# Prompt attention: compressed-block scores of a head group computed together in PSUM bank 3, once per group

A Trainium2 kernel in raw Bass, reviewed for correctness before it was run.

## The reference

~~~python
import jax
import jax.numpy as jnp
from jax import lax
import numpy as np
D_MODEL = 1024
BATCH = 1
SEQ = 1024
DEPTH = 1
DEC_BATCH = 8
DEC_SEQ = 1
PAST_LEN = 2048
PAGE_SIZE = 128
HEAD_DIM = 64
RET_WIDTH = D_MODEL // 2
RET_HEADS = RET_WIDTH // HEAD_DIM
NSA_WIDTH = D_MODEL - RET_WIDTH
NSA_HEADS = NSA_WIDTH // HEAD_DIM
NSA_KV_HEADS = 2
NSA_GROUP = NSA_HEADS // NSA_KV_HEADS
KV_WIDTH = NSA_KV_HEADS * HEAD_DIM
MIX_WIDTH = RET_WIDTH + NSA_WIDTH
N_BRANCH = 3
IN_SPLITS = (RET_WIDTH, RET_WIDTH, RET_WIDTH, RET_WIDTH, NSA_WIDTH,
             KV_WIDTH, KV_WIDTH, KV_WIDTH, KV_WIDTH, KV_WIDTH, KV_WIDTH,
             NSA_HEADS * N_BRANCH)
IN_WIDTH = 4 * RET_WIDTH + NSA_WIDTH + 6 * KV_WIDTH + NSA_HEADS * N_BRANCH
D_FF = 4 * D_MODEL
CMP_BLOCK = 64
CMP_HIDDEN = HEAD_DIM
N_SELECT = 16
WINDOW = 512
Q_BLOCK = 128
RET_CHUNK = 128
ROPE_BASE = 10000.0
EPS = 1e-6
NEG = -1e30
SCALE = HEAD_DIM ** -0.5
kernel_name = 'hymba_retnet_nsa_step'
def rmsnorm(x, w):
    xf = x.astype(jnp.float32)
    y = xf * lax.rsqrt(jnp.mean(xf * xf, axis=-1, keepdims=True) + EPS)
    return (y * w).astype(x.dtype)
def rope(x, pos):
    half = HEAD_DIM // 2
    inv = ROPE_BASE ** (-jnp.arange(half, dtype=jnp.float32) / half)
    ang = pos.astype(jnp.float32)[:, None] * inv
    cos, sin = jnp.cos(ang)[:, None, :], jnp.sin(ang)[:, None, :]
    x1, x2 = x[..., :half].astype(jnp.float32), x[..., half:].astype(jnp.float32)
    return jnp.concatenate([x1 * cos - x2 * sin, x1 * sin + x2 * cos], -1).astype(x.dtype)
def mix_inputs(x, pos, ln_w, w_in):
    B, T, _ = x.shape
    h = rmsnorm(x, ln_w)
    parts = jnp.split(h @ w_in, np.cumsum(IN_SPLITS)[:-1].tolist(), axis=-1)
    rq, rk, rv, rg, nq, ck, cv, sk, sv, wk, wv, gt = parts
    rq = rope(rq.reshape(B, T, RET_HEADS, HEAD_DIM), pos)
    rk = rope(rk.reshape(B, T, RET_HEADS, HEAD_DIM), pos) * SCALE
    rv = rv.reshape(B, T, RET_HEADS, HEAD_DIM)
    nq = nq.reshape(B, T, NSA_KV_HEADS, NSA_GROUP, HEAD_DIM)
    kv = [t.reshape(B, T, NSA_KV_HEADS, HEAD_DIM) for t in (ck, cv, sk, sv, wk, wv)]
    gates = jax.nn.sigmoid(gt.astype(jnp.float32)).reshape(
        B, T, NSA_KV_HEADS, NSA_GROUP, N_BRANCH).astype(x.dtype)
    return (rq, rk, rv, rg, nq, gates, kv[0], kv[1], kv[2], kv[3], kv[4], kv[5])
def retention_chunkwise(q, k, v, s0, chunk):
    B, T, H, d = q.shape
    n = T // chunk
    lg = jnp.log1p(-jnp.exp2(-5.0 - jnp.arange(H, dtype=jnp.float32)))
    i = jnp.arange(chunk, dtype=jnp.float32)
    diff = i[:, None] - i[None, :]
    inner = jnp.where(diff >= 0, jnp.exp(lg[:, None, None] * jnp.maximum(diff, 0.0)), 0.0)
    q_dec = jnp.exp(lg[None, :] * (i[:, None] + 1.0))[None, :, :, None]
    k_dec = jnp.exp(lg[None, :] * (chunk - 1.0 - i[:, None]))[None, :, :, None]
    c_dec = jnp.exp(lg * chunk)[None, :, None, None]
    def blocks(t):
        return t.astype(jnp.float32).reshape(B, n, chunk, H, d).swapaxes(0, 1)
    def step(s, xs):
        qc, kc, vc = xs
        a = jnp.einsum('bihd,bjhd->bhij', qc, kc) * inner
        o = jnp.einsum('bhij,bjhd->bihd', a, vc) + jnp.einsum('bihd,bhde->bihe', qc, s) * q_dec
        s = s * c_dec + jnp.einsum('bjhd,bjhe->bhde', kc * k_dec, vc)
        return s, o
    s, o = lax.scan(step, s0.astype(jnp.float32), (blocks(q), blocks(k), blocks(v)))
    return o.swapaxes(0, 1).reshape(B, T, H, d).astype(q.dtype), s.astype(s0.dtype)
def retention_out(o, g, gn_w):
    B, T, H, d = o.shape
    of = o.astype(jnp.float32)
    mu = jnp.mean(of, -1, keepdims=True)
    var = jnp.mean(jnp.square(of - mu), -1, keepdims=True)
    y = ((of - mu) * lax.rsqrt(var + EPS)).reshape(B, T, H * d) * gn_w
    return (jax.nn.silu(g.astype(jnp.float32)) * y).astype(o.dtype)
def compress(rows, pos_emb, w1, w2):
    B, T, G, d = rows.shape
    nb = T // CMP_BLOCK
    blk = rows[:, :nb * CMP_BLOCK].reshape(B, nb, CMP_BLOCK, G, d) + pos_emb[:, None, :]
    h = jax.nn.gelu(jnp.einsum('bnlgd,ldf->bngf', blk, w1))
    return jnp.einsum('bngf,fd->bngd', h, w2)
def cmp_attend(q, kc, vc, pos_q):
    nb = kc.shape[1]
    s = jnp.einsum('bqgrd,bngd->bqgrn', q, kc).astype(jnp.float32) * SCALE
    valid = ((jnp.arange(nb) + 1) * CMP_BLOCK - 1)[None, :] <= pos_q[:, None]
    vm = valid[None, :, None, None, :]
    p = jnp.where(vm, jax.nn.softmax(jnp.where(vm, s, NEG), axis=-1), 0.0)
    o = jnp.einsum('bqgrn,bngd->bqgrd', p.astype(vc.dtype), vc)
    return o, p
def select_blocks(p, pos_q):
    nb = p.shape[-1]
    imp = jnp.sum(p, axis=3)
    cur = (pos_q // CMP_BLOCK).astype(jnp.int32)
    cand = jnp.arange(nb)[None, :] < cur[:, None]
    imp = jnp.where(cand[None, :, None, :], imp, -1.0)
    val, idx = lax.top_k(imp, min(N_SELECT - 1, nb))
    cur_b = jnp.broadcast_to(cur[None, :, None, None], idx.shape[:-1] + (1,))
    idx = jnp.concatenate([cur_b, idx.astype(jnp.int32)], -1)
    ok = jnp.concatenate([jnp.ones(cur_b.shape, dtype=bool), val >= 0.0], -1)
    return idx, ok
def sel_attend(q, kg, vg, pos_q, tok, ok):
    s = jnp.einsum('...qgrd,...qgskd->...qgrsk', q, kg).astype(jnp.float32) * SCALE
    mask = jnp.expand_dims(ok[..., None] & (tok <= pos_q[:, None, None, None]), -3)
    s = jnp.where(mask, s, NEG)
    p = jax.nn.softmax(s.reshape(s.shape[:-2] + (-1,)), axis=-1).reshape(s.shape)
    return jnp.einsum('...qgrsk,...qgskd->...qgrd', p.astype(vg.dtype), vg)
def sel_prompt(q, k_rows, v_rows, idx, ok):
    B, T, G, R, d = q.shape
    nq = T // Q_BLOCK
    S = idx.shape[-1]
    g_ix = jnp.arange(G)[None, :, None, None]
    offs = jnp.arange(CMP_BLOCK, dtype=jnp.int32)
    def one(args):
        i, qi, ii, oi = args
        b = i // nq
        pos_q = (i % nq) * Q_BLOCK + jnp.arange(Q_BLOCK, dtype=jnp.int32)
        tok = ii[..., None] * CMP_BLOCK + offs
        kb = k_rows[b][tok, g_ix]
        vb = v_rows[b][tok, g_ix]
        return sel_attend(qi, kb, vb, pos_q, tok, oi)
    out = lax.map(one, (jnp.arange(B * nq), q.reshape(B * nq, Q_BLOCK, G, R, d),
                        idx.reshape(B * nq, Q_BLOCK, G, S), ok.reshape(B * nq, Q_BLOCK, G, S)))
    return out.reshape(B, T, G, R, d)
def sel_sample(q, pool_k, pool_v, page_table, new_k, new_v, idx, ok, pos_q):
    DB, Qn, G, _ = new_k.shape
    past_len = page_table.shape[1] * PAGE_SIZE
    tok = idx[..., None] * CMP_BLOCK + jnp.arange(CMP_BLOCK, dtype=jnp.int32)
    b_ix = jnp.arange(DB)[:, None, None, None, None]
    g_ix = jnp.arange(G)[None, None, :, None, None]
    tp = jnp.minimum(tok, past_len - 1)
    phys = page_table[b_ix, tp // PAGE_SIZE]
    tn = jnp.clip(tok - past_len, 0, Qn - 1)
    is_past = (tok < past_len)[..., None]
    kg = jnp.where(is_past, pool_k[phys, tp % PAGE_SIZE, g_ix], new_k[b_ix, tn, g_ix])
    vg = jnp.where(is_past, pool_v[phys, tp % PAGE_SIZE, g_ix], new_v[b_ix, tn, g_ix])
    return sel_attend(q, kg, vg, pos_q, tok, ok)
def window_attend(q, k, v, pos_q, pos_k):
    s = jnp.einsum('...qgrd,...kgd->...qgrk', q, k).astype(jnp.float32) * SCALE
    dpos = pos_q[..., :, None] - pos_k[..., None, :]
    mask = (dpos >= 0) & (dpos < WINDOW) & (pos_k[..., None, :] >= 0)
    s = jnp.where(mask[..., :, None, None, :], s, NEG)
    p = jax.nn.softmax(s, axis=-1)
    return jnp.einsum('...qgrk,...kgd->...qgrd', p.astype(v.dtype), v)
def window_prompt(q, k, v):
    B, T, G, R, d = q.shape
    nq = T // Q_BLOCK
    nw = WINDOW // Q_BLOCK
    kl = (nw + 1) * Q_BLOCK
    bi = jnp.arange(nq)[:, None] + jnp.arange(nw + 1)[None, :]
    pos_q = jnp.arange(T, dtype=jnp.int32).reshape(nq, Q_BLOCK)
    pos_k = (jnp.arange(nq, dtype=jnp.int32)[:, None] - nw) * Q_BLOCK + jnp.arange(kl, dtype=jnp.int32)[None, :]
    def band(r):
        rp = jnp.pad(r, ((nw * Q_BLOCK, 0), (0, 0), (0, 0))).reshape(nq + nw, Q_BLOCK, G, d)
        return rp[bi].reshape(nq, kl, G, d)
    def one(args):
        qs, ks, vs = args
        return window_attend(qs.reshape(nq, Q_BLOCK, G, R, d), band(ks), band(vs), pos_q, pos_k)
    return lax.map(one, (q, k, v)).reshape(B, T, G, R, d)
def window_sample(q, buf_k, buf_v, new_k, new_v, pos_q, past_len):
    wb = buf_k.shape[1]
    qn = new_k.shape[1]
    k = jnp.concatenate([buf_k, new_k], 1)
    v = jnp.concatenate([buf_v, new_v], 1)
    pos_k = jnp.concatenate([past_len - wb + jnp.arange(wb, dtype=jnp.int32),
                             past_len + jnp.arange(qn, dtype=jnp.int32)])
    return window_attend(q, k, v, pos_q, pos_k), k[:, -wb:], v[:, -wb:]
def gather_pages(pool, page_table):
    DB, NP = page_table.shape
    return pool[page_table].reshape(DB, NP * PAGE_SIZE, NSA_KV_HEADS, HEAD_DIM)
def nsa_combine(gates, o_cmp, o_sel, o_win):
    B, T = o_cmp.shape[:2]
    o = gates[..., 0:1] * o_cmp + gates[..., 1:2] * o_sel + gates[..., 2:3] * o_win
    return o.reshape(B, T, NSA_WIDTH)
def finish(x, ret_y, nsa_y, w_o, ln_post_mix, ln_pre_ffn, w_up, w_down, ln_post_ffn):
    mix = jnp.concatenate([ret_y, nsa_y], -1) @ w_o
    h = x + rmsnorm(mix, ln_post_mix)
    f = jnp.square(jax.nn.relu(rmsnorm(h, ln_pre_ffn) @ w_up)) @ w_down
    return h + rmsnorm(f, ln_post_ffn)
def setup_inputs(seed: int = 0) -> dict:
    key = jax.random.key(seed)
    ks = jax.random.split(key, 32)
    f32 = jnp.float32
    n_pages = PAST_LEN // PAGE_SIZE
    n_phys = (DEC_BATCH * n_pages * 5) // 4
    win_len = min(WINDOW, PAST_LEN)
    def nrm(k, shape, s):
        return jax.random.normal(k, shape, f32) * s
    def gain(k, n):
        return 1.0 + 0.05 * jax.random.normal(k, (DEPTH, n), f32)
    page_table = jax.random.permutation(ks[0], n_phys)[:DEC_BATCH * n_pages].reshape(
        DEC_BATCH, n_pages).astype(jnp.int32)
    pool = (DEPTH, n_phys, PAGE_SIZE, NSA_KV_HEADS, HEAD_DIM)
    wbuf = (DEPTH, DEC_BATCH, win_len, NSA_KV_HEADS, HEAD_DIM)
    return {
        'x_prompt': nrm(ks[1], (BATCH, SEQ, D_MODEL), 1.0),
        'x_sample': nrm(ks[2], (DEC_BATCH, DEC_SEQ, D_MODEL), 1.0),
        'state_ret': nrm(ks[3], (DEPTH, DEC_BATCH, RET_HEADS, HEAD_DIM, HEAD_DIM), 1.0),
        'cache_cmp_k': nrm(ks[4], pool, 1.0),
        'cache_cmp_v': nrm(ks[5], pool, 1.0),
        'cache_sel_k': nrm(ks[6], pool, 1.0),
        'cache_sel_v': nrm(ks[7], pool, 1.0),
        'cache_win_k': nrm(ks[8], wbuf, 1.0),
        'cache_win_v': nrm(ks[9], wbuf, 1.0),
        'page_table': page_table,
        'ln_pre_mix': gain(ks[10], D_MODEL),
        'w_in': nrm(ks[11], (DEPTH, D_MODEL, IN_WIDTH), D_MODEL ** -0.5),
        'ret_gn_w': gain(ks[12], RET_WIDTH),
        'cmp_pos_k': nrm(ks[13], (DEPTH, CMP_BLOCK, HEAD_DIM), 0.1),
        'cmp_w1_k': nrm(ks[14], (DEPTH, CMP_BLOCK, HEAD_DIM, CMP_HIDDEN), (CMP_BLOCK * HEAD_DIM) ** -0.5),
        'cmp_w2_k': nrm(ks[15], (DEPTH, CMP_HIDDEN, HEAD_DIM), CMP_HIDDEN ** -0.5),
        'cmp_pos_v': nrm(ks[16], (DEPTH, CMP_BLOCK, HEAD_DIM), 0.1),
        'cmp_w1_v': nrm(ks[17], (DEPTH, CMP_BLOCK, HEAD_DIM, CMP_HIDDEN), (CMP_BLOCK * HEAD_DIM) ** -0.5),
        'cmp_w2_v': nrm(ks[18], (DEPTH, CMP_HIDDEN, HEAD_DIM), CMP_HIDDEN ** -0.5),
        'w_o': nrm(ks[19], (DEPTH, MIX_WIDTH, D_MODEL), MIX_WIDTH ** -0.5),
        'ln_post_mix': gain(ks[20], D_MODEL),
        'ln_pre_ffn': gain(ks[21], D_MODEL),
        'w_up': nrm(ks[22], (DEPTH, D_MODEL, D_FF), D_MODEL ** -0.5),
        'w_down': nrm(ks[23], (DEPTH, D_FF, D_MODEL), D_FF ** -0.5),
        'ln_post_ffn': gain(ks[24], D_MODEL),
    }
def reference(x_prompt, x_sample, state_ret, cache_cmp_k, cache_cmp_v, cache_sel_k, cache_sel_v,
              cache_win_k, cache_win_v, page_table, ln_pre_mix, w_in, ret_gn_w,
              cmp_pos_k, cmp_w1_k, cmp_w2_k, cmp_pos_v, cmp_w1_v, cmp_w2_v,
              w_o, ln_post_mix, ln_pre_ffn, w_up, w_down, ln_post_ffn):
    B, T, _ = x_prompt.shape
    DB, Tn, _ = x_sample.shape
    past_len = page_table.shape[1] * PAGE_SIZE
    pos_p = jnp.arange(T, dtype=jnp.int32)
    pos_s = past_len + jnp.arange(Tn, dtype=jnp.int32)
    win_p = min(WINDOW, T)
    xp, xs = x_prompt, x_sample
    rs_p, ck_p, cv_p, sk_p, sv_p, wk_p, wv_p = [], [], [], [], [], [], []
    rs_s, ck_s, cv_s, sk_s, sv_s, wk_s, wv_s = [], [], [], [], [], [], []
    for l in range(DEPTH):
        tail = (w_o[l], ln_post_mix[l], ln_pre_ffn[l], w_up[l], w_down[l], ln_post_ffn[l])
        rq, rk, rv, rg, nq, gates, ck, cv, sk, sv, wk, wv = mix_inputs(xp, pos_p, ln_pre_mix[l], w_in[l])
        s0 = jnp.zeros((B, RET_HEADS, HEAD_DIM, HEAD_DIM), xp.dtype)
        ro, rs = retention_chunkwise(rq, rk, rv, s0, min(RET_CHUNK, T))
        kc = compress(ck, cmp_pos_k[l], cmp_w1_k[l], cmp_w2_k[l])
        vc = compress(cv, cmp_pos_v[l], cmp_w1_v[l], cmp_w2_v[l])
        o_cmp, p = cmp_attend(nq, kc, vc, pos_p)
        idx, ok = select_blocks(p, pos_p)
        o_sel = sel_prompt(nq, sk, sv, idx, ok)
        o_win = window_prompt(nq, wk, wv)
        xp = finish(xp, retention_out(ro, rg, ret_gn_w[l]), nsa_combine(gates, o_cmp, o_sel, o_win), *tail)
        rs_p.append(rs); ck_p.append(ck); cv_p.append(cv); sk_p.append(sk); sv_p.append(sv)
        wk_p.append(wk[:, T - win_p:]); wv_p.append(wv[:, T - win_p:])
        rq, rk, rv, rg, nq, gates, ck, cv, sk, sv, wk, wv = mix_inputs(xs, pos_s, ln_pre_mix[l], w_in[l])
        ro, rs = retention_chunkwise(rq, rk, rv, state_ret[l], Tn)
        kc = compress(jnp.concatenate([gather_pages(cache_cmp_k[l], page_table), ck], 1),
                      cmp_pos_k[l], cmp_w1_k[l], cmp_w2_k[l])
        vc = compress(jnp.concatenate([gather_pages(cache_cmp_v[l], page_table), cv], 1),
                      cmp_pos_v[l], cmp_w1_v[l], cmp_w2_v[l])
        o_cmp, p = cmp_attend(nq, kc, vc, pos_s)
        idx, ok = select_blocks(p, pos_s)
        o_sel = sel_sample(nq, cache_sel_k[l], cache_sel_v[l], page_table, sk, sv, idx, ok, pos_s)
        o_win, nwk, nwv = window_sample(nq, cache_win_k[l], cache_win_v[l], wk, wv, pos_s, past_len)
        xs = finish(xs, retention_out(ro, rg, ret_gn_w[l]), nsa_combine(gates, o_cmp, o_sel, o_win), *tail)
        rs_s.append(rs); ck_s.append(ck); cv_s.append(cv); sk_s.append(sk); sv_s.append(sv)
        wk_s.append(nwk); wv_s.append(nwv)
    return (xp, xs,
            jnp.stack(rs_p), jnp.stack(ck_p), jnp.stack(cv_p), jnp.stack(sk_p), jnp.stack(sv_p),
            jnp.stack(wk_p), jnp.stack(wv_p),
            jnp.stack(rs_s), jnp.stack(ck_s), jnp.stack(cv_s), jnp.stack(sk_s), jnp.stack(sv_s),
            jnp.stack(wk_s), jnp.stack(wv_s))
_drawn_inputs = setup_inputs
def setup_inputs(seed=0):
    import zlib
    import numpy as np
    out = dict(_drawn_inputs(seed))
    spreads = {}
    factors = {'cmp_pos_k': 7.002}
    for name, (base, spread) in spreads.items():
        noise = np.random.default_rng([zlib.crc32(name.encode()), seed]).standard_normal(out[name].shape)
        drawn = base * np.exp(spread * noise) if base else spread * noise
        out[name] = jnp.asarray(drawn.astype(out[name].dtype))
    for name, factor in factors.items():
        out[name] = (out[name] * factor).astype(out[name].dtype)
    return out
~~~

## The kernel before

This version passed the check below.

Parts that the change does not touch are left out, as marked.

~~~python
import math
from contextlib import ExitStack
import numpy as np
import concourse.bass as bass
from concourse import mybir
ALU = mybir.AluOpType
ACT = mybir.ActivationFunctionType
AX = mybir.AxisListType
F32 = mybir.dt.float32
F32R = mybir.dt.float32r
BF16 = mybir.dt.bfloat16
I32 = mybir.dt.int32
P = 128
D_MODEL, SEQ, DEC = 1024, 1024, 8
HD = 64
RH, NH, G, R = 8, 8, 2, 4
PAST, PAGE, WIN = 2048, 128, 512
D_FF = 4096
CB = 64
IN_W = 3352
EPS = 1e-6
NEG = -1e30
SCALE = HD ** -0.5
TOK = SEQ + DEC
TN = TOK // 3
KT = D_MODEL // P
NB = SEQ // P
NPG = PAST // PAGE
NBLK = PAST // CB
NSEL = 15
QUARTERS = 4
ROWS = DEC * NH
CP = 40
_COLS = [("ident", P), ("perm", P), ("center", P), ("ones", P), ("causal", P), ("winlow", P),
# ... lines 35 to 37 left out
_DEC_COLS = [("ownblocks", DEC * G * NBLK), ("ownrow", DEC), ("earlier", NBLK * NBLK), ("headrows", ROWS)]
# ... lines 39 to 44 left out
CO, CW = _places(_COLS)
DO, DW = _places(_DEC_COLS)
# ... lines 47 to 100 left out
class Stage(ExitStack):
# ... lines 102 to 105 left out
    def semaphore(self, name):
        self.taken.append(self.nc.alloc_semaphore(name=f"{self.tag}_{name}"))
# ... lines 108 to 326 left out
def stage_project(nc, m, ps, io):
    with Stage(nc, "proj") as ctx:
# ... lines 329 to 368 left out
        PAIRS = NB // 2
        NQ0, TAIL0 = 16, 20
        COLUMNS = ([j * P + c for j in range(4) for c in (0, 512, 1024, 1536)] + [2048 + i * P for i in range(4)] +
# ... lines 372 to 383 left out
        def _(pe):
            def swap_halves(j, x, t):
# ... lines 386 to 388 left out
                if j >= 2:
                    pe.wait_ge(normed, 3 * (j - 2) + 1)
                pe.matmul(ps[:, 5, 0:TN], m.c("perm"), (qT, kT)[x][j % 2][:, chunk(t)], start=True, stop=True).then_inc(swapped, 1)
            def turn_v(j):
                pe.wait_ge(w.bank_free, w.evacuated(4 * j + 2, 2))
# ... lines 394 to 454 left out
            def center(j, t):
# ... lines 456 to 458 left out
                if t == 2:
                    pe.wait_ge(gated, 3 * j + 1)
                pe.matmul(ps[:, 3 + t % 2, 0:TN], m.c("center"), m.mixT[:, j, chunk(t)], start=True, stop=True).then_inc(centered, 1)
            def variance(j, first, end):
                pe.wait_ge(squared, 3 * j + (2 if end <= 5 else 3))
# ... lines 464 to 468 left out
            def turn_rstd(j):
                pe.wait_ge(rstd_wide, 2 * j + 2)
                pe.wait_ge(gated, 3 * j + 3)
                pe.wait_ge(swap_read, min(6 * (j + 2), 24))
                for i in (NB, *range(NB)):
                    n = P if i < NB else DEC
# ... lines 475 to 526 left out
        def _(act):
# ... lines 528 to 531 left out
            for turn, slot in slots:
# ... lines 533 to 566 left out
                elif slot == 11:
# ... lines 568 to 570 left out
                    for e, (part, wide) in enumerate(((rs[:, 0:2 * NB], vT[j % 2][:, 0:SEQ].rearrange("p (a f) -> p a f", f=HD)),
                                                      (rs[0:DEC, 2 * NB:], kv_dec[:, 0, :].rearrange("p (a f) -> p a f", f=HD)))):
                        act.wait_ge(rstd_ready, 2 * j + e + 1)
                        act.activation(wide, part.unsqueeze(2).broadcast_to(list(wide.shape)), ACT.Copy).then_inc(rstd_wide, 1)
            for c in range(7):
                if c < 6:
# ... lines 577 to 584 left out
        def _(dve):
# ... lines 586 to 629 left out
            def mask(j, pair):
# ... lines 631 to 633 left out
                dve.tensor_tensor(aT[pair % 2][:], ps[:, 3:5, 0:2 * P].rearrange("p a (b n) -> p a b n", n=P),
                                  m.c("inner")[:, j * 2 * P:(j + 1) * 2 * P].rearrange("p (a n) -> p a n", n=P).unsqueeze(2)
                                  .broadcast_to([P, 2, 2, P]), ALU.mult).then_inc(scores_masked, 1)
            def gate(j, t):
                dve.wait_ge(squared, 3 * j + t + 1)
# ... lines 639 to 747 left out
def stage_cache(nc, m, ps, io):
    with Stage(nc, "cache") as ctx:
# ... lines 750 to 768 left out
        A, W = m.A, m.M + 4 * TOK * 4
# ... lines 770 to 802 left out
        scratch = nc.dram_tensor("gate_rows", [DEC, NH * 3], F32, kind="Internal").ap()
        caches = [io["cache_cmp_k"][0], io["cache_cmp_v"][0]]
        rounds = [(kv, r) for kv in range(2) for r in range(2)]
        SECOND_OUT = (6, 8, 14, 18)
        SECOND_BANK = (4, 7)
# ... lines 808 to 810 left out
        ROUND_SHARES = {"sp": (0, 24), "act": (24, 24), "pool": (48, 16)}
# ... lines 812 to 816 left out
        SHARES = {"sp": (0, 8), "act": (8, 4), "pool": (12, 4)}
# ... lines 818 to 831 left out
        def load_v(eng, who, b):
# ... lines 833 to 836 left out
            load_batch(eng, who, pages[b % 4], "v", b, v_loaded[who][b % 4])
        def wait_loaded(eng, loaded, at, times):
            for who, (_, count) in SHARES.items():
                eng.wait_ge(loaded[who][at], 16 * (count + (who == "pool")) * times)
        block = ctx.enter_context(nc.Block())
        @block.sync
# ... lines 843 to 868 left out
        def _(pool):
            pool.wait_ge(table_loaded, 16)
            load_round(pool, "pool", 0)
            pool.memset(m.kcpT[:], 0.0).then_inc(zeroed, 1)
            pool.memset(m.vcp[:], 0.0).then_inc(zeroed, 1)
            pool.tensor_copy(slab[0][:, 128:144, :], m.ck_tok[:, 0:NB, :].rearrange("p b (g d) -> p (b g) d", g=G)).then_inc(prompt_in, 1)
# ... lines 875 to 885 left out
        def _(pe):
# ... lines 887 to 904 left out
            def second_product(n):
# ... lines 906 to 911 left out
                for h in range(2):
                    rows = slice(h * HD, (h + 1) * HD)
                    out = ps[:, SECOND_BANK[h], :]
                    if kv == 0:
                        w = 128 if r else 144
                        last = pe.matmul(out[0:HD, 0:w], w2[rows, 0, :], hid[rows, 0:w], start=True, stop=True)
                    else:
                        last = pe.matmul(out[:, 0:HD], hid[rows, 0:128], w2[rows, 1, :], start=True, stop=True)
                        if r == 0:
                            for g in range(G):
                                last = pe.matmul(out[32 * h:32 * h + NB, HD * (1 + g):HD * (2 + g)], hid[rows, 128 + g:144:2],
                                                 w2[rows, 1, :], start=True, stop=True)
                last.then_inc(second_made, 1)
            def score(n):
# ... lines 926 to 939 left out
            for n in range(5 * DEC):
# ... lines 941 to 950 left out
                if n == 3:
                    pe.wait_ge(second_out, SECOND_OUT[3])
                    pe.matmul(ps[0:ROWS, 7, :], qc[:].rearrange("p b h -> p (b h)"), m.kcsT[:], start=True, stop=True).then_inc(cmp_scores, 1)
                if c in (2, 4):
                    score(n - 2)
                    score(n - 1)
                elif c == 0 and n:
                    score(n - 1)
                if n == 20:
                    pe.wait_ge(cmp_dve, 6)
                    pe.wait_ge(const_loaded, 16)
                    pe.matmul(ps[0:ROWS, 7, 0:NBLK], take("headrows"), imp[:, 0, :], start=True, stop=True).then_inc(importance, 1)
            score(5 * DEC - 1)
            pe.wait_ge(cmp_dve, 7)
# ... lines 965 to 979 left out
            for c in range(4):
                pe.matmul(common, pT[:, 20 + c, :], m.vcs[:, c, :], start=(c == 0), stop=False)
            for w, v in enumerate((m.sv_tok, m.wv_tok)):
                pe.matmul(common, pnT[:, w, :], v[0:DEC, NB, :], start=False, stop=(w == 1))
            for b in range(DEC):
                wait_loaded(pe, v_loaded, b % 4, b // 4 + 1)
# ... lines 986 to 993 left out
        def _(act):
# ... lines 995 to 998 left out
            for n, (kv, r) in enumerate(rounds):
# ... lines 1000 to 1016 left out
                for h in range(2):
                    src = ps[:, SECOND_BANK[h], :]
                    if kv == 0:
                        act.activation(m.kcsT[0:HD, (2 * r + h) * P:(2 * r + h + 1) * P], src[0:HD, 0:128], ACT.Copy, scale=0.5).then_inc(second_out, 1)
                        if r == 0:
                            for b in range(2):
                                act.activation(m.kcpT[b * HD:(b + 1) * HD, :, 32 * h:32 * h + NB],
                                               src[0:HD, 128:144].rearrange("p (n g) -> p g n", g=G), ACT.Copy, scale=0.5).then_inc(second_out, 1)
                    else:
# ... lines 1026 to 1029 left out
            act.wait_ge(cmp_dve, 3)
            act.activation(pc[:], pc[:], ACT.Exp, bias=col[:, 1:2], accum_out=col[:, 2:3]).then_inc(cmp_exp, 1)
            for b in range(4, DEC):
                load_k(act, "act", b)
# ... lines 1034 to 1039 left out
            act.wait_ge(soft_dve, 9)
            act.activation(p[:, 0:PAST + 1], p[:, 0:PAST + 1], ACT.Exp, bias=col[:, 6:7], accum_out=col[:, 8:9]).then_inc(soft_exp, 1)
            act.wait_ge(soft_dve, 11)
            act.activation(p[:, PAST + 1:], p[:, PAST + 1:], ACT.Exp, bias=col[:, 7:8], accum_out=col[:, 9:10]).then_inc(soft_exp, 1)
            for i in range(3):
                act.wait_ge(p_turned, i + 1)
# ... lines 1046 to 1054 left out
        def _(dve):
# ... lines 1056 to 1058 left out
            def gelu(n):
# ... lines 1060 to 1063 left out
                if r == 0:
                    dve.tensor_tensor(bias[:, kv:kv + 1], own[:, 144:145], other[:, 144:145], ALU.add).then_inc(bias_ready, 1)
                    dve.wait_ge(bias_ready, kv + 1)
                dve.scalar_tensor_tensor(xh[:, 0:w], own[:, 0:w], bias[:, kv:kv + 1], other[:, 0:w], ALU.add, ALU.add).then_inc(hidden_in, 1)
                dve.wait_ge(hidden_in, n + 1)
                dve.tensor_tensor(uh[:, 0:w], xh[:, 0:w], xh[:, 0:w], ALU.mult).then_inc(gelu_dve, 1)
# ... lines 1070 to 1078 left out
            for h in range(NH):
                src = m.nqT[(h % 2) * HD:(h % 2 + 1) * HD, h // 2, SEQ:TOK]
                dve.tensor_copy(qc[:, :, h], src).then_inc(q_ready, 1)
            for w, kd in enumerate((m.selkT, m.winkT)):
# ... lines 1083 to 1089 left out
            for h in range(NH):
                g = h // R
                src = m.nqT[(h % 2) * HD:(h % 2 + 1) * HD, h // 2, SEQ:TOK]
                flat = qz[g * HD:(g + 1) * HD].rearrange("p b r -> p (b r)")
                dve.tensor_copy(flat[:, h:h + (ROWS + NH) * (DEC - 1) + 1:ROWS + NH], src).then_inc(q_ready, 1)
# ... lines 1095 to 1109 left out
            step.fence(dve)
            step.done(dve.tensor_reduce(col[:, 0:1], pc[:], AX.X, ALU.max))
            copy_k(6, 7)
            step.fence(dve)
# ... lines 1114 to 1125 left out
            step.done(dve.tensor_reduce(imp[:, 0, :].rearrange("p (h q) -> p h q", h=2),
                                        halves[:].rearrange("p (h b q g) -> p h q b g", h=2, b=4, g=G), AX.XY, ALU.add))
            copy_k(12, 21)
            dve.wait_ge(importance, 1)
            step.done(dve.tensor_copy(imp[:, 1, :], ps[0:ROWS, 7, 0:NBLK]))
            copy_k(21, 22)
            step.fence(dve)
            mine = imp[:, 1, :].unsqueeze(2).broadcast_to([ROWS, NBLK, NBLK])
            others = imp[:, 1, :].unsqueeze(1).broadcast_to([ROWS, NBLK, NBLK])
            step.done(dve.tensor_tensor(gt[:], others, mine, ALU.is_gt))
            copy_k(22, 23)
# ... lines 1137 to 1144 left out
            step.fence(dve)
            step.done(dve.tensor_reduce(imp[:, 2, :], gt[:], AX.X, ALU.add))
            copy_k(26, 27)
            step.fence(dve)
# ... lines 1149 to 1153 left out
            for c in (0, 2, 1, 3):
# ... lines 1155 to 1158 left out
                soft.done(dve.tensor_tensor(p[:, cols].rearrange("p (q h t) -> p q h t", q=4, h=2),
                                            scores.rearrange("p (q h t) -> p q h t", q=4, h=2),
                                            imp[:, 3, :].rearrange("p (h q) -> p q h", h=2)[:, 4 * c:4 * c + 4].unsqueeze(3)
                                            .broadcast_to([ROWS, 4, 2, CB]), ALU.add))
            dve.wait_ge(new_scores, 1)
            soft.done(dve.tensor_copy(p[:, PAST:PAST + 1 + WIN + 1:WIN + 1], ps[0:ROWS, 7, 0:2]))
            dve.wait_ge(win_out, 1)
            soft.done(dve.memset(p[:, PAST + 1:PAST + 2], NEG))
            soft.fence(dve)
            soft.done(dve.tensor_reduce(col[:, 4:5], p[:, 0:PAST + 1], AX.X, ALU.max))
            soft.fence(dve)
            soft.done(dve.tensor_scalar(col[:, 6:7], col[:, 4:5], -1.0, None, ALU.mult))
            soft.done(dve.tensor_reduce(col[:, 5:6], p[:, PAST + 1:], AX.X, ALU.max))
            soft.fence(dve)
            soft.done(dve.tensor_scalar(col[:, 7:8], col[:, 5:6], -1.0, None, ALU.mult))
# ... lines 1174 to 1186 left out
            out.fence(dve)
            out.done(dve.tensor_tensor(o_sum[:], o_sum[:], take("ownrow").unsqueeze(2).broadcast_to([ROWS, DEC, P]), ALU.mult))
            out.fence(dve)
            out.done(dve.tensor_reduce(o_row[:], o_sum[:].rearrange("p b f -> p f b"), AX.X, ALU.add))
            out.fence(dve)
            out.done(dve.tensor_tensor(o_row[:], o_row[:], ps[0:ROWS, 4, 0:P], ALU.add))
# ... lines 1193 to 1197 left out
def stage_attend(nc, m, ps, io):
    with Stage(nc, "att") as ctx:
        s = ctx.semaphore
        casts, sel_scores, win_scores, maxima = s("casts"), s("sel_scores"), s("win_scores"), s("maxima")
        exps, coef, scaled = s("exps"), s("coef"), s("scaled")
        k_hi, k_lo, q_hi, q_lo, half_out = s("k_hi"), s("k_lo"), s("q_hi"), s("q_lo"), s("half_out")
        turned, copied = s("turned"), s("copied")
        cmp_turned, cmp_copied, out_made, out_copied = s("cmp_turned"), s("cmp_copied"), s("out_made"), s("out_copied")
        PW = SEQ + WIN + P + CP
        p = [m.place(f"att_p{i}", [P, PW], F32, m.ring + 6816 * i) for i in range(3)]
        pcm = [m.place(f"att_p_cmp{i}", [P, R, CP], F32, m.ring + 20448 + 640 * i) for i in range(2)]
        col = m.place("att_columns", [P, 3, 12], F32, m.ring + 21728)
        bias_bf = m.place("att_cmp_bias", [P, NB, CP], BF16, m.ring + 21888)
        q_split = [m.place(f"att_q_split{i}", [P, NH // 2, 2, P], F32R, m.A + 57344 + 4096 * i) for i in range(2)]
        half = m.place("att_out_half", [HD, 4, P], F32, m.A + 65536)
        tok = (NB + 1) * P * 4
        o = m.N + 8 * TOK * 4
        sel_hi = m.place("sel_kT_hi", [P, G, SEQ], F32R, o)
        win_hi = m.place("win_kT_hi", [P, G, SEQ], F32R, o + 4 * tok)
        sel_lo = m.place("sel_kT_lo", [P, G, TOK], F32R, m.N + 4 * TOK * 4)
        win_lo = m.place("win_kT_lo", [P, G, TOK], F32R, m.N + 6 * TOK * 4)
        pT = [m.place(f"att_pT{i}", [P, 13, R, P], F32, m.A + 26624 * i) for i in range(2)]
        pcT = [m.place(f"att_p_cmpT{i}", [CP, R, P], F32, m.A + 53248 + 2048 * i) for i in range(2)]
        steps = [(i, g, r) for i in range(NB) for g in range(G) for r in range(R)]
        KW = WIN // P + 1
        def window(i):
            return max(0, i - KW + 1), i + 1
        groups, first_group = [], []
        for k, (i, g, r) in enumerate(steps):
            n = i + 1 + min(i + 1, KW)
            first_group.append(len(groups))
            groups += [(k, a, min(a + 4, n)) for a in range(0, n, 4)]
        first_group.append(len(groups))
        def block_cols(i, a):
            return slice(a * P, (a + 1) * P) if a <= i else slice(SEQ + (a - i - 1) * P, SEQ + (a - i) * P)
        block = ctx.enter_context(nc.Block())
        @block.tensor
        def _(pe):
            def keys(bank, g, a, w, hi, lo, q):
                for n, k in enumerate((hi, lo)):
                    if w == P:
                        last = pe.matmul(ps[:, bank, 0:2 * P].rearrange("p (a n) -> p a n", n=P), q,
                                         k[:, g, a:a + P].unsqueeze(1).broadcast_to([P, 2, P]), start=(n == 0), stop=(n == 1))
                    else:
                        last = pe.matmul(ps[:, bank, 0:w], q, k[:, g, a:a + w], start=(n == 0), stop=(n == 1))
                return last
            def sel_keys(k):
                i, g, r = steps[k]
                h = g * R + r
                q = q_split[i % 2][:, h // 2, h % 2, :]
                if g == 0 and r == 0:
                    pe.wait_ge(q_lo, 2 * i + 2)
                if k:
                    pe.wait_ge(exps, 3 * k - 2)
                for a in range(0, (i + 1) * P, 512):
                    keys(a // 512, g, a, min(512, (i + 1) * P - a), sel_hi, sel_lo, q)
                pe.matmul(ps[:, i // 4, (i % 4) * P:(i % 4 + 1) * P], m.ident_bf[:], m.causal_bf[:], start=False, stop=True,
                          skip_group_check=True).then_inc(sel_scores, 1)
            def other_keys(k):
                i, g, r = steps[k]
                h = g * R + r
                q = q_split[i % 2][:, h // 2, h % 2, :]
                if k:
                    pe.wait_ge(exps, 3 * k)
                lo, hi = window(i)
                for a in range(lo, hi, 4):
                    keys(2 + (a - lo) // 4, g, a * P, min(hi - a, 4) * P, win_hi, win_lo, q)
                    if a == lo and i >= KW - 1:
                        pe.matmul(ps[:, 2, 0:P], m.ident_bf[:], m.winlow_bf[:], start=False, stop=True, skip_group_check=True)
                    if a + 4 >= hi:
                        at = hi - 1 - lo
                        pe.matmul(ps[:, 2 + at // 4, (at % 4) * P:(at % 4 + 1) * P], m.ident_bf[:], m.causal_bf[:],
                                  start=False, stop=True, skip_group_check=True)
                rows = slice((h % 2) * HD, (h % 2 + 1) * HD)
                pe.matmul(ps[:, 3, 256:256 + CP], m.nqT[rows, h // 2, i * P:(i + 1) * P], m.kcpT[rows, g, :],
                          start=(i < KW - 1), stop=True, skip_group_check=True)
                pe.matmul(ps[:, 3, 256:256 + CP], m.ident_bf[:], bias_bf[:, i, :], start=False, stop=True,
                          skip_group_check=True).then_inc(win_scores, 1)
            def turn(k):
                i, g, r = steps[k]
                pe.wait_ge(scaled, 3 * (k + 1))
                for n in range(first_group[k], first_group[k + 1]):
                    _, a, b = groups[n]
                    if n >= 2:
                        pe.wait_ge(copied, n - 1)
                    for x in range(a, b):
                        last = pe.transpose(ps[:, 4 + n % 2, (x - a) * P:(x - a + 1) * P], p[k % 3][:, block_cols(i, x)], m.c("ident"))
                    last.then_inc(turned, 1)
                if r == R - 1:
                    grp = k // R
                    if grp >= 2:
                        pe.wait_ge(out_copied, 2 * (grp - 1))
                    for x in range(R):
                        last = pe.transpose(ps[0:CP, 6 + grp % 2, x * P:(x + 1) * P], pcm[grp % 2][:, x, :], m.c("ident"))
                    last.then_inc(cmp_turned, 1)
            def output(grp, part):
                i, g, _ = steps[grp * R]
                n = i + 1 + min(i + 1, KW)
                lo, _ = window(i)
                if part == 0:
                    pe.wait_ge(copied, first_group[(grp + 1) * R])
                    pe.wait_ge(cmp_copied, grp + 1)
                rows = slice(g * HD, (g + 1) * HD)
                out = [ps[e * HD:(e + 1) * HD, 6 + grp % 2, :] for e in range(2)]
                pairs = (n + 2) // 2
                first, end = 2 * (pairs * part // 4), min(2 * (pairs * (part + 1) // 4), n + 1)
                for y in range(first, end):
                    if y == 0:
                        last = pe.matmul(out[1], m.vcp[:, rows], pcT[grp % 2][:], start=True, stop=False)
                    else:
                        x = y - 1
                        v = m.sv_tok[:, x, rows] if x <= i else m.wv_tok[:, lo + x - i - 1, rows]
                        last = pe.matmul(out[x % 2], v, pT[grp % 2][:, x, :, :], start=(x == 0), stop=(x >= n - 2))
                if part == 3:
                    last.then_inc(out_made, 1)
# ... lines 1313 to 1324 left out
        def _(act):
            def split_q(i):
                for e in range(2):
                    rows = slice(e * HD, (e + 1) * HD)
                    act.activation(q_split[i % 2][rows, :, e, :], m.nqT[rows, :, i * P:(i + 1) * P], ACT.Copy).then_inc(q_hi, 1)
            act.activation(sel_hi[:], m.selkT[:, :, 0:SEQ], ACT.Copy).then_inc(k_hi, 1)
            act.activation(win_hi[:], m.winkT[:, :, 0:SEQ], ACT.Copy).then_inc(k_hi, 1)
            split_q(0)
            for k in range(len(steps) + 2):
                if k % 8 == 2 and k // 8 + 1 < NB:
                    split_q(k // 8 + 1)
                if k >= 2:
                    t = k - 2
                    for n in range(first_group[t], first_group[t + 1]):
                        _, a, b = groups[n]
                        act.wait_ge(turned, n + 1)
                        if t % R == 0 and t // R >= 2:
                            act.wait_ge(out_made, t // R - 1)
                        act.activation(pT[(t // R) % 2][:, a:b, t % R, :],
                                       ps[:, 4 + n % 2, 0:(b - a) * P].rearrange("p (a n) -> p a n", n=P), ACT.Copy).then_inc(copied, 1)
                    if t % R == R - 1:
                        grp = t // R
                        act.wait_ge(cmp_turned, grp + 1)
                        act.activation(pcT[grp % 2][:], ps[0:CP, 6 + grp % 2, :].rearrange("p (a n) -> p a n", n=P), ACT.Copy).then_inc(cmp_copied, 1)
                if k < len(steps):
                    i, g, r = steps[k]
                    grp = k // R
                    if k >= 3:
                        act.wait_ge(turned, first_group[k - 2])
                    if k >= 2 * R and r == 0:
                        act.wait_ge(cmp_turned, grp - 1)
                    c = col[:, k % 3, :]
                    act.wait_ge(maxima, 3 * k + 1)
                    w = (i + 1) * P
                    act.activation(p[k % 3][:, 0:w], ps[:, 0:2, :].rearrange("p a n -> p (a n)")[:, 0:w], ACT.Exp,
                                   bias=c[:, 1:2], accum_out=c[:, 4:5]).then_inc(exps, 1)
                    act.wait_ge(maxima, 3 * k + 3)
                    w = min(i + 1, KW) * P
                    act.activation(p[k % 3][:, SEQ:SEQ + w], ps[:, 2:4, :].rearrange("p a n -> p (a n)")[:, 0:w], ACT.Exp,
                                   bias=c[:, 2:3], accum_out=c[:, 5:6]).then_inc(exps, 1)
                    act.activation(pcm[grp % 2][:, r, :], ps[:, 3, 256:256 + CP], ACT.Exp, bias=c[:, 0:1],
                                   accum_out=c[:, 3:4]).then_inc(exps, 1)
        @block.vector
        def _(dve):
            def split_q(i):
                for e in range(2):
                    rows, other = slice(e * HD, (e + 1) * HD), slice((1 - e) * HD, (2 - e) * HD)
                    dve.wait_ge(q_hi, 2 * i + e + 1)
                    dve.tensor_tensor(q_split[i % 2][other, :, e, :], m.nqT[rows, :, i * P:(i + 1) * P],
                                      q_split[i % 2][rows, :, e, :].bitcast(F32), ALU.subtract).then_inc(q_lo, 1)
            def add_halves(grp):
                i, g, _ = steps[grp * R]
                dve.wait_ge(out_made, grp + 1)
                if grp:
                    dve.wait_ge(out_copied, 2 * grp)
                dve.tensor_copy(half[:], ps[HD:P, 6 + grp % 2, :].rearrange("p (a n) -> p a n", n=P)).then_inc(half_out, 1)
                dve.wait_ge(half_out, grp + 1)
                for e in range(2):
                    dve.tensor_tensor(m.mixT[e * HD:(e + 1) * HD, 4 + 2 * g:6 + 2 * g, i * P:(i + 1) * P],
                                      ps[0:HD, 6 + grp % 2, :].rearrange("p (a e n) -> p e a n", e=2, n=P)[:, e],
                                      half[:].rearrange("p (a e) n -> p e a n", e=2)[:, e], ALU.add).then_inc(out_copied, 1)
            dve.tensor_copy(bias_bf[:], m.c("cmpbias").rearrange("p (a n) -> p a n", n=CP)).then_inc(casts, 1)
            for n, (k, hi, lo) in enumerate(((m.selkT, sel_hi, sel_lo), (m.winkT, win_hi, win_lo))):
                dve.wait_ge(k_hi, n + 1)
                dve.tensor_tensor(lo[:, :, 0:SEQ], k[:, :, 0:SEQ], hi[:].bitcast(F32), ALU.subtract).then_inc(k_lo, 1)
            split_q(0)
            for k in range(len(steps) + 2):
                if k < len(steps):
                    i, g, r = steps[k]
                    c = col[:, k % 3, :]
                    dve.wait_ge(sel_scores, k + 1)
                    if k >= 3:
                        dve.wait_ge(scaled, 3 * (k - 2))
                    dve.tensor_reduce(c[:, 1:2], ps[:, 0:2, :].rearrange("p a n -> p (a n)")[:, 0:(i + 1) * P], AX.X, ALU.max, negate=True).then_inc(maxima, 1)
                if 1 <= k <= len(steps):
                    t = k - 1
                    i, g, r = steps[t]
                    h = g * R + r
                    c = col[:, t % 3, :]
                    dve.wait_ge(exps, 3 * (t + 1))
                    dve.reciprocal(c[:, 6:9], c[:, 3:6]).then_inc(coef, 1)
                    dve.wait_ge(coef, 2 * t + 1)
                    dve.tensor_tensor(c[:, 9:12], c[:, 6:9], m.gate_tok[:, i, 3 * h:3 * h + 3], ALU.mult).then_inc(coef, 1)
                    dve.wait_ge(coef, 2 * t + 2)
                    w = (i + 1) * P
                    dve.tensor_scalar(p[t % 3][:, 0:w], p[t % 3][:, 0:w], c[:, 10:11], None, ALU.mult).then_inc(scaled, 1)
                    w = min(i + 1, KW) * P
                    dve.tensor_scalar(p[t % 3][:, SEQ:SEQ + w], p[t % 3][:, SEQ:SEQ + w], c[:, 11:12], None, ALU.mult).then_inc(scaled, 1)
                    pc = pcm[(t // R) % 2][:, r, :]
                    dve.scalar_tensor_tensor(pc, pc, c[:, 9:10], m.c("cmpvalid")[:, i * CP:(i + 1) * CP], ALU.mult, ALU.mult).then_inc(scaled, 1)
                if k % 8 == 3 and k // 8 + 1 < NB:
                    split_q(k // 8 + 1)
                if k < len(steps):
                    i, g, r = steps[k]
                    c = col[:, k % 3, :]
                    dve.wait_ge(win_scores, k + 1)
                    dve.tensor_reduce(c[:, 2:3], ps[:, 2:4, :].rearrange("p a n -> p (a n)")[:, 0:min(i + 1, KW) * P], AX.X, ALU.max, negate=True).then_inc(maxima, 1)
                    dve.tensor_reduce(c[:, 0:1], ps[:, 3, 256:256 + CP], AX.X, ALU.max, negate=True).then_inc(maxima, 1)
                if k % R == 2 and k >= 2 * R + 2:
                    add_halves(k // R - 2)
            add_halves(len(steps) // R - 2)
            add_halves(len(steps) // R - 1)
def rstd_tiles(m, ps, bank, acc, rep, sums_in, spread, mean_in, root, ready):
    def pe_part(pe):
        for t in range(3):
            sums_in(pe, t)
            pe.matmul(ps[:, bank + t, 0:TN], m.c("ones"), acc[:, t * TN:(t + 1) * TN], start=True, stop=True).then_inc(spread, 1)
    def dve_part(dve):
        for t in range(3):
            dve.wait_ge(spread, t + 1)
            dve.tensor_scalar(rep[:, t * TN:(t + 1) * TN], ps[:, bank + t, 0:TN], 1.0 / D_MODEL, EPS, ALU.mult,
                              ALU.add).then_inc(mean_in, 1)
        for t in range(3):
            dve.wait_ge(root, t + 1)
            dve.reciprocal(rep[:, t * TN:(t + 1) * TN], rep[:, t * TN:(t + 1) * TN]).then_inc(ready, 1)
    def act_part(act):
        for t in range(3):
            act.wait_ge(mean_in, t + 1)
            act.activation(rep[:, t * TN:(t + 1) * TN], rep[:, t * TN:(t + 1) * TN], ACT.Sqrt).then_inc(root, 1)
    return pe_part, act_part, dve_part
def stage_mix(nc, m, ps, io, h_rows):
    with Stage(nc, "mix") as ctx:
        s = ctx.semaphore
        w = Stream(ctx, m, ps)
        mix_hi, mix_lo = s("mix_hi"), s("mix_lo")
        x_loaded, xs_loaded = s("x_loaded"), s("xs_loaded")
        squared, summed = s("squared"), s("summed")
        spread1, mean1, root1, ready1 = s("spread1"), s("mean1"), s("root1"), s("ready1")
        x_turned, normed, h_ready, h_squared, h_summed = s("x_turned"), s("normed"), s("h_ready"), s("h_squared"), s("h_summed")
        cleared, n_hi, n_lo, h_stored = s("cleared"), s("n_hi"), s("n_lo"), s("h_stored")
        hT = m.place("mixed_then_h", [P, KT, TOK], F32, m.M)
        x = m.place("x_rows_again", [P, NB, D_MODEL], F32, m.N)
        xs = m.place("x_decoded_again", [DEC, D_MODEL], F32, m.N + 32768)
        o = m.N + 36864
# ... lines 1459 to 1465 left out
        CH = KT
        def span(h):
            return (slice(0, 512), slice(512, 1024), slice(SEQ, TOK))[h]
        pe_rstd1, act_rstd1, dve_rstd1 = rstd_tiles(m, ps, 3, acc, rep, lambda pe, t: pe.wait_ge(summed, 3 * KT + 3),
                                                    spread1, mean1, root1, ready1)
# ... lines 1471 to 1513 left out
        def _(act):
            for kt in range(KT):
                act.activation(m.hi[:, kt, :], m.mixT[:, kt, :], ACT.Copy).then_inc(mix_hi, 1)
            w.round_hi(act, 0, 0, 0)
            def evacuate(n, kt):
# ... lines 1519 to 1532 left out
            for u, (kt, h) in enumerate(units):
                cols = span(h)
                act.wait_ge(h_ready, u + 1)
                act.activation(m.hi[:, kt, cols], hT[:, kt, cols], ACT.Copy, scale=m.lnT[:, 16 + kt:17 + kt]).then_inc(n_hi, 1)
                if u >= 3:
                    act.wait_ge(h_summed, u - 2)
                act.activation(tmp[u % 3][:, 0:cols.stop - cols.start], hT[:, kt, cols], ACT.Square).then_inc(h_squared, 1)
        @block.vector
        def _(dve):
            w.start_loads(dve)
            dve.sem_inc(summed, 3)
            for kt in range(KT):
                dve.wait_ge(mix_hi, kt + 1)
                dve.tensor_tensor(m.lo[:, kt, :], m.mixT[:, kt, :], m.hi[:, kt, :].bitcast(F32), ALU.subtract).then_inc(mix_lo, 1)
            w.reduce_lo(dve, 0, 0, 0)
            def add_squares(n):
# ... lines 1549 to 1565 left out
            def reduce_h(u):
                kt, h = units[u]
                cols = span(h)
                dve.wait_ge(n_hi, u + 1)
                dve.scalar_tensor_tensor(m.lo[:, kt, cols], hT[:, kt, cols], m.lnT[:, 16 + kt:17 + kt],
                                         m.hi[:, kt, cols].bitcast(F32), ALU.mult, ALU.subtract).then_inc(n_lo, 1)
            for u, (kt, h) in enumerate(units):
                cols = span(h)
# ... lines 1574 to 1581 left out
def stage_mlp(nc, m, ps, io, h_rows):
    with Stage(nc, "mlp") as ctx:
# ... lines 1584 to 1598 left out
        PAIRS = KT // 2
        block = ctx.enter_context(nc.Block())
        def quarters(eng, up_chunk, down_chunk):
            def quarter(q, last):
# ... lines 1603 to 1605 left out
                with eng.Fori(0, PAIRS - last) as i:
                    for t in range(2):
                        down_chunk(q, i, t, False)
                if last:
                    for t in range(2):
                        down_chunk(q, PAIRS - 1, t, t == 1)
            with eng.Fori(0, QUARTERS - 1) as q:
                quarter(q, False)
            quarter(QUARTERS - 1, 1)
        def n_up(q, i, t):
            return q * 16 + (i * 2 + t)
        def n_down(q, i, t):
            return q * 16 + (i * 2 + (8 + t))
        def tile_of(buf, i, t, cols):
            return buf[:, bass.ds(i * 2 + t, 1), cols].rearrange("p a n -> p (a n)")
        @block.sync
        def _(sp):
# ... lines 1623 to 1679 left out
        def _(dve):
# ... lines 1681 to 1686 left out
            def up_chunk(q, i, t):
                w.reduce_lo(dve, n_up(q, i, t + 1), 1 - t, q * 8 + (i + t))
                for x in range(4):
                    if x < 3:
                        dve.wait_ge(w.tile_done, q * 48 + (i * 6 + (3 * t + x + 7)))
                        dve.scalar_tensor_tensor(r[x][:], ps[:, x, 0:TN], 0.0, m.rstd_ffn[:, x * TN:(x + 1) * TN], ALU.max, ALU.mult).then_inc(w.bank_free, 1)
                    if x:
                        cols = slice((x - 1) * TN, x * TN)
# ... lines 1695 to 1705 left out
def stage_out(nc, m, ps, io):
    with Stage(nc, "out") as ctx:
# ... lines 1708 to 1717 left out
        HALVES = (slice(0, SEQ // 2), slice(SEQ // 2, TOK))
# ... lines 1719 to 1766 left out
def build(nc, io):
    m = Memory(nc)
    h_rows = nc.dram_tensor("h_features", [P, KT, TOK], F32, kind="Internal").ap()
    with ExitStack() as ctx:
        ps = ctx.enter_context(nc.psum_tensor("psum", [P, 8, 512], F32))
# ... lines 1772 to 1778 left out
_INS = ["x_prompt", "x_sample", "state_ret", "cache_cmp_k", "cache_cmp_v", "cache_sel_k", "cache_sel_v",
# ... lines 1780 to 1782 left out
_ROWS_P, _ROWS_S = (1, 1, SEQ, G, HD), (1, DEC, 1, G, HD)
_OUTS = [("y_prompt", (1, SEQ, D_MODEL)), ("y_sample", (DEC, 1, D_MODEL)),
# ... lines 1785 to 1790 left out
def kernel(**inputs):
# ... lines 1792 to 1797 left out
    for name in _INS:
        a = _np.ascontiguousarray(inputs[name])
        arrays[f"in_{name}"] = a
        io[name] = nc.dram_tensor(f"in_{name}", a.shape, _mybir.dt.from_np(a.dtype), kind="ExternalInput").ap()
    arrays["in_const"], arrays["in_dec_const"] = constants()
    io["const"] = nc.dram_tensor("in_const", (P, CW), F32, kind="ExternalInput").ap()
    io["dec_const"] = nc.dram_tensor("in_dec_const", (ROWS, DW), F32, kind="ExternalInput").ap()
    for name, shape in _OUTS:
        io[name] = nc.dram_tensor(f"out_{name}", shape, F32, kind="ExternalOutput").ap()
# ... lines 1807 to 1810 left out
~~~

## The change

The compressed-block scores of the four heads in a key/value group are now produced together at the group's first head, in four adjacent 40-column strips of PSUM bank 3. One broadcast bias matmul then covers all four strips, replacing a score matmul and a bias matmul at every head. The query operand becomes the existing hi/lo `q_split` tile, contracted over all 128 partitions against `kcpT`, whose two halves hold the same keys. ACT and DVE read the strip of their own head at each step.

~~~diff
--- before.py
+++ after.py
@@ -1252,28 +1252,33 @@
                 for a in range(0, (i + 1) * P, 512):
                     keys(a // 512, g, a, min(512, (i + 1) * P - a), sel_hi, sel_lo, q)
                 pe.matmul(ps[:, i // 4, (i % 4) * P:(i % 4 + 1) * P], m.ident_bf[:], m.causal_bf[:], start=False, stop=True,
                           skip_group_check=True).then_inc(sel_scores, 1)
+            def group_blocks(i, g):
+                for x in range(R):
+                    h = g * R + x
+                    pe.matmul(ps[:, 3, 256 + x * CP:256 + (x + 1) * CP], q_split[i % 2][:, h // 2, h % 2, :].bitcast(F32), m.kcpT[:, g, :],
+                              start=(i < KW - 1 and x == 0), stop=True, skip_group_check=True)
+                return pe.matmul(ps[:, 3, 256:256 + R * CP].rearrange("p (a n) -> p a n", n=CP), m.ident_bf[:],
+                                 bias_bf[:, i, :].unsqueeze(1).broadcast_to([P, R, CP]), start=False, stop=True, skip_group_check=True)
             def other_keys(k):
                 i, g, r = steps[k]
                 h = g * R + r
                 q = q_split[i % 2][:, h // 2, h % 2, :]
                 if k:
                     pe.wait_ge(exps, 3 * k)
                 lo, hi = window(i)
                 for a in range(lo, hi, 4):
-                    keys(2 + (a - lo) // 4, g, a * P, min(hi - a, 4) * P, win_hi, win_lo, q)
+                    last = keys(2 + (a - lo) // 4, g, a * P, min(hi - a, 4) * P, win_hi, win_lo, q)
                     if a == lo and i >= KW - 1:
                         pe.matmul(ps[:, 2, 0:P], m.ident_bf[:], m.winlow_bf[:], start=False, stop=True, skip_group_check=True)
                     if a + 4 >= hi:
                         at = hi - 1 - lo
-                        pe.matmul(ps[:, 2 + at // 4, (at % 4) * P:(at % 4 + 1) * P], m.ident_bf[:], m.causal_bf[:],
+                        last = pe.matmul(ps[:, 2 + at // 4, (at % 4) * P:(at % 4 + 1) * P], m.ident_bf[:], m.causal_bf[:],
                                   start=False, stop=True, skip_group_check=True)
-                rows = slice((h % 2) * HD, (h % 2 + 1) * HD)
-                pe.matmul(ps[:, 3, 256:256 + CP], m.nqT[rows, h // 2, i * P:(i + 1) * P], m.kcpT[rows, g, :],
-                          start=(i < KW - 1), stop=True, skip_group_check=True)
-                pe.matmul(ps[:, 3, 256:256 + CP], m.ident_bf[:], bias_bf[:, i, :], start=False, stop=True,
-                          skip_group_check=True).then_inc(win_scores, 1)
+                if r == 0:
+                    last = group_blocks(i, g)
+                last.then_inc(win_scores, 1)
             def turn(k):
                 i, g, r = steps[k]
                 pe.wait_ge(scaled, 3 * (k + 1))
                 for n in range(first_group[k], first_group[k + 1]):
@@ -1361,9 +1366,9 @@
                     act.wait_ge(maxima, 3 * k + 3)
                     w = min(i + 1, KW) * P
                     act.activation(p[k % 3][:, SEQ:SEQ + w], ps[:, 2:4, :].rearrange("p a n -> p (a n)")[:, 0:w], ACT.Exp,
                                    bias=c[:, 2:3], accum_out=c[:, 5:6]).then_inc(exps, 1)
-                    act.activation(pcm[grp % 2][:, r, :], ps[:, 3, 256:256 + CP], ACT.Exp, bias=c[:, 0:1],
+                    act.activation(pcm[grp % 2][:, r, :], ps[:, 3, 256 + r * CP:256 + (r + 1) * CP], ACT.Exp, bias=c[:, 0:1],
                                    accum_out=c[:, 3:4]).then_inc(exps, 1)
         @block.vector
         def _(dve):
             def split_q(i):
@@ -1418,9 +1423,9 @@
                     i, g, r = steps[k]
                     c = col[:, k % 3, :]
                     dve.wait_ge(win_scores, k + 1)
                     dve.tensor_reduce(c[:, 2:3], ps[:, 2:4, :].rearrange("p a n -> p (a n)")[:, 0:min(i + 1, KW) * P], AX.X, ALU.max, negate=True).then_inc(maxima, 1)
-                    dve.tensor_reduce(c[:, 0:1], ps[:, 3, 256:256 + CP], AX.X, ALU.max, negate=True).then_inc(maxima, 1)
+                    dve.tensor_reduce(c[:, 0:1], ps[:, 3, 256 + r * CP:256 + (r + 1) * CP], AX.X, ALU.max, negate=True).then_inc(maxima, 1)
                 if k % R == 2 and k >= 2 * R + 2:
                     add_halves(k // R - 2)
             add_halves(len(steps) // R - 2)
             add_halves(len(steps) // R - 1)
~~~

## The check

The check is the build for the chip, then a run in the instruction-level simulator with its race detector on. The run must end, and the outputs must be finite and agree with the reference within bounds. The ways it can end:

A. it passes
B. a data race: two accesses to the same memory (SBUF, PSUM or DRAM) that nothing orders, a PSUM bank conflict among them
C. a semaphore race: a wait that different increments can meet, or an increment or clear that is not ordered with a wait and can change what the wait sees
D. deadlock or hang: instructions wait on each other for ever, whether the build finds the cycle, the simulator stops, or the run times out
E. NaN or inf turns up in an output or on the way
F. wrong values: finite, but they differ from the reference by more than the check allows
G. a read of memory that was never written or still holds another tile's data, or an access out of bounds
H. the build refuses the kernel: no space, an operand or instruction that the hardware rules do not allow, or a check of the builder such as low-precision accumulation
I. the chip stops the program with an error

## The review, before the run

**Written-bits in bank 3 (highest risk).** The strips occupy columns 256 to 256+4·40=416, inside the 512-column bank. The window keys of a fifth block write columns 0:256, because `w == P` doubles the output, so the regions are disjoint.

- For i<4 the window fits in bank 2. Strip x=0 has `start=(i < KW - 1 and x == 0)` true and clears the whole bank. Strips 1 to 3 find clear bits and overwrite, and the bias matmul then adds to all four.
- For i≥4 the window `keys` start in bank 3 clears the bits first. All four strips therefore overwrite with start=False, and the bias adds once. The old code relied on the same behaviour for its single strip.

**Strips surviving r=1..3.** For i≥4 each later head runs `keys` into bank 3 with start=True, while the strips of heads 1 to 3 are still unread. The Trainium skill's PSUM page says that such a start clears bits, not data. No later matmul in the group adds to columns 256:416, so the cleared bits do no harm.

The passing version already reads such data. `second_product` issues several start=True outputs in one bank and quadrant before one evacuation, and `turn` packs four transposes into one bank. This place deserves the least trust, but it closes.

**Reuse of bank 3.** `other_keys(k)` still waits `exps, 3 * k`. The third exp of step k-1 is the last strip read by ACT, and it comes after `maxima` 3k, the last DVE read. PE therefore touches banks 2 and 3 only after both readers finish. This covers the r>0 window writes and the next group's overwrite. Because ACT waits `maxima, 3 * k + 3`, it never shares bank 3 with DVE.

**Semaphore counts.** `win_scores` rises exactly once per step.

- At r=0 it rises on the returned bias matmul.
- At r>0 it rises on `last`. The final loop trip always has `a + 4 >= hi`, so `last` is the causal matmul, the final PE write of the step. The winlow matmul is not assigned to `last` but comes earlier in PE order.
- DVE's wait of k+1 is met by the same count as before. Strips written at r=0 are ordered before the r>0 reads by that step's increment and every later one.

**Query operand.** `split_q` puts hi of head parity e in rows e and the residual in the other rows. The cache stage writes `m.kcpT[b * HD:(b + 1) * HD, ...]` from the same source for b=0 and 1, and the memset zeroes the rest. The 128-row product is therefore (hi+lo)·k, not twice the score. Head indices `h // 2, h % 2` match the old `rows` selection. The residual is rounded again to F32R, which is negligible here.

**Lifetime of q_split.** Readiness comes from `q_lo, 2 * i + 2` in `sel_keys`, which the window keys already need. ACT rewrites the buffer of block i-1 at k=8i+2. By then it has passed `maxima` for step 8i+1, hence every PE read of block i-1. `group_blocks` reads no later than the window keys did.

**Selection.** With 16 prompt blocks and up to 15 past blocks taken, every past block is selected. Small score differences cannot change the ranking.

**Shapes and build.**
- `bitcast(F32)` on F32R tiles is already used by DVE, and the matmul pairs F32 with F32.
- The bias output is [P,4,40] and the moving operand is a stride-0 broadcast of [P,40], the form `keys` already uses with `broadcast_to([P, 2, P])`.
- All new matmuls set `skip_group_check=True`.
- DVE and ACT both read `256 + r * CP`, matching the strip index x=r.

**Uninitialised reads.** Every strip is written at the group's r=0 before any read. Columns 128:256 of bank 3 are never read.

**Deadlock.** No wait was added or moved.

Chances: A 93%, B 1%, C 0.5%, D 0.5%, E 0.5%, F 2%, G 1%, H 1%, I 0.5%.

Forecast: A.

## The result

The version passed the check. It also gave the right result on a Trainium2 chip.

## An earlier try

An earlier version of this change failed with a data race:

~~~text
PsumBankConflict: PSUM bank conflict (core 0): PE WRITE(psum) and the earlier PE WRITE(psum) both use PSUM bank 3, partitions 0-31, and nothing orders them: the earlier instruction is PE instruction #3490 and engine PE is only synchronized with PE instructions through #3483. PSUM collision: two Tensor Engine matmuls from different row tiles (stationary operands at SBUF partitions 0 and 64, tiling mode 64x128) write the same PSUM bank quadrant (partitions 0-127 and 0-127) without ordering. The PE array runs different row tiles of one tiling mode concurrently; on trn2 this is NRT error 1004 (PSUM_COLLISION) at 4 or more fp32 columns per matmul and silently wrong sums at 1-2 columns. Order the two with a semaphore wait, or put them on different banks. (neuron-cc's scheduler fences such pairs, in a pass concourse does not run; Tile serializes the accesses to each PSUM bank.)
Prior Instruction I-9570 :  PE Matmult out=[dt.float32@psum_set+1792:[[4096, 128], [1, 40]]] in=[dt.float32@cmp_kT_prompt_75_set:[[80, 64], [1, 40]], dt.float32@nqT_65_set:[[4128, 64], [1, 128]]] start_tensor_calc=True stop_tensor_calc=True tile_size=(64, 128) tile_position=(0, 0) 
[cut]
~~~

From that version to this one:

~~~diff
--- before.py
+++ after.py
@@ -1250,20 +1250,19 @@
                 if k:
                     pe.wait_ge(exps, 3 * k - 2)
                 for a in range(0, (i + 1) * P, 512):
                     keys(a // 512, g, a, min(512, (i + 1) * P - a), sel_hi, sel_lo, q)
                 pe.matmul(ps[:, i // 4, (i % 4) * P:(i % 4 + 1) * P], m.ident_bf[:], m.causal_bf[:], start=False, stop=True,
                           skip_group_check=True).then_inc(sel_scores, 1)
             def group_blocks(i, g):
                 for x in range(R):
                     h = g * R + x
-                    rows = slice((h % 2) * HD, (h % 2 + 1) * HD)
-                    pe.matmul(ps[:, 3, 256 + x * CP:256 + (x + 1) * CP], m.nqT[rows, h // 2, i * P:(i + 1) * P], m.kcpT[rows, g, :],
+                    pe.matmul(ps[:, 3, 256 + x * CP:256 + (x + 1) * CP], q_split[i % 2][:, h // 2, h % 2, :].bitcast(F32), m.kcpT[:, g, :],
                               start=(i < KW - 1 and x == 0), stop=True, skip_group_check=True)
                 return pe.matmul(ps[:, 3, 256:256 + R * CP].rearrange("p (a n) -> p a n", n=CP), m.ident_bf[:],
                                  bias_bf[:, i, :].unsqueeze(1).broadcast_to([P, R, CP]), start=False, stop=True, skip_group_check=True)
             def other_keys(k):
                 i, g, r = steps[k]
                 h = g * R + r
                 q = q_split[i % 2][:, h // 2, h % 2, :]
                 if k:
                     pe.wait_ge(exps, 3 * k)
~~~

## Which parts matter

Each of these was run through the same check:

- the change without its part at lines 1269 to 1275 (from `pe.matmul(ps[:, 2 + at // 4, (at % 4) * P:(at % 4 + 1) * P], m.ident_b`) of the kernel before: gave wrong values ("output 0 (1, 1024, 1024): relative error 1.877e-01 (under 2e-2 is asked for); farthest at (0, 73, 500): -0.6249204277992249 for 2.0418975353240967 / output 1 (8, 1, 1024): relative error 1.579e-05 (under 2e-2 is asked for); farthest at (1, 0, 484): -0.647258460521698 for -0.6473881006240845 / output 2 (1, 1, 8, 64, 64): relative error 8.089e-06 (under 2e-2 is asked for); farthest at (0, 0, 5, 33, 57): -2.614922285079956 for -2.614534854888916")
- the change without its part at lines 1422 to 1422 (from `dve.tensor_reduce(c[:, 0:1], ps[:, 3, 256:256 + CP], AX.X, ALU.max, ne`) of the kernel before: passed the check

## Why

**One row tile per group (the place the earlier try settles).** The earlier version formed the four strips from `m.nqT[rows, h // 2, i * P:(i + 1) * P]` against `m.kcpT[rows, g, :]`, with 64 rows per head. Adjacent heads alternate between partitions 0 and 64, and nothing on PE waits between them.

The check stopped there: "two Tensor Engine matmuls from different row tiles (stationary operands at SBUF partitions 0 and 64, tiling mode 64x128) write the same PSUM bank quadrant". The printed prior instruction writes `psum_set+1792`. That is 3·512+256, strip x=0 of bank 3, and it is 40 columns wide. The strips do not overlap, but that does not help, because the conflict is per bank and quadrant.

The kernel before also alternated row tiles in bank 3, one per step. After the first step, each `other_keys` call there began with `pe.wait_ge(exps, 3 * k)`, and that chain ordered them.

The repair replaces only the operands: `q_split[i % 2][:, h // 2, h % 2, :].bitcast(F32)` with `m.kcpT[:, g, :]`. All 128 rows are contracted, so every strip uses the same full row tile and program order suffices.

**The product is still the right number.** For head parity e, `q_split` holds the rounded query in rows e and the residual in the other rows. The cache stage fills both halves of `kcpT` from the same source (`for b in range(2)`). The sum is (hi+lo)·k. If both halves held hi, the score would be doubled (not run).

**Written-bits.** In blocks 0 to 3, `start=(i < KW - 1 and x == 0)` clears the bank once. Strips 1 to 3 overwrite and the bias matmul adds to all four. Without `and x == 0`, each strip would clear the bits of the ones before it, and the bias would overwrite strips 0 to 2 (not run).

In blocks 4 to 7 the fifth window block's `keys` does the clearing before the strips. At r=1..3 it clears again while later strips are still unread: 4·2·3 = 24 times. By the Trainium skill's PSUM page a start clears bits and leaves data, and no later matmul in the group adds to columns 256:416.

**Readers against the next write.** DVE's strip reduce makes `maxima` 3k+3. ACT waits for that before its second exp, and its strip exp makes `exps` 3(k+1). PE's wait at the next step therefore follows both readers.

**Counts.** `last.then_inc(win_scores, 1)` fires once per step. It sits on the bias matmul at r=0 and on the final causal matmul otherwise.

**Runs with a part left out.** With the old producer lines kept and the new readers in place, output 0 had relative error 1.877e-01. Only the first strip was then written, so heads r=1..3 read stale columns. The group's call to `group_blocks` is necessary.

With the DVE reduce left at 256:296, the check passed. That maximum is only the shift inside the exp, and each head divides by its own sum, so the maximum of the group's first head also served here. The `r * CP` in the reduce is not needed for this check, though a head whose scores far exceed the first head's would lose the protection against overflow (not run).

**Not settled.** No run isolates the `x == 0` condition or the mid-group clears. The passing version's errors are not printed, and neither is any timing.

## On a chip

Little is left open, since this version also gave the right result on a Trainium2 chip, which covers the bits cleared in the middle of a group and the stride-0 bias operand as exercised there. By the tool message, the earlier version's conflict would be NRT error 1004 on trn2; no chip run of it is shown. Speed is not shown.

## The review in hindsight

The forecast was right. The deciding steps were the two-case reading of the start flags and the chain from `maxima` through `exps` back to PE, both with the numbers worked out.

There is one real gap. Under "Reuse of bank 3" the review orders PE against ACT and DVE but never PE against PE. It treats "Query operand" purely as a question of numbers: "The 128-row product is therefore (hi+lo)·k, not twice the score." It never says that the 128 rows are what keep four back-to-back writes to one bank legal. The 64-row form fails exactly there, so the place named as deserving the least trust was not the nearest fault.

The printed code offered the hint. The deleted line slices `rows` by head parity, and `second_product` puts its two 64-row halves on different banks with `SECOND_BANK[h]`. The Trainium skill's PSUM page also says that different row tiles may not write one bank at the same time. The review cites `second_product` as a precedent for several starts in one bank without mentioning that separation.

## What to carry to other kernels

When matmuls that were one per step are gathered back to back into one PSUM bank, list the start partition and row count of each stationary operand. Two 64-row tiles of one tiling mode, at partitions 0 and 64, that write the same bank and quadrant conflict even on disjoint columns, unless a PE wait for something that follows the first one's completion, or an explicit drain on PE, stands between them. Here a full 128-row contraction in every strip removed the conflict, and the extra rows had to add the right terms. Then check that a start clears the bank at or before the first strip and that nothing accumulates onto a strip after a later clear.
